# A change to a kernel

A Trainium2 kernel in Tile. Each change is traced through the code before it is run; then its result is given, and at the end why.

## The inputs

From the reference program:

~~~python
D_MODEL = 1024
BATCH = 1
SEQ = 512
DEPTH = 2
N_EVEN = (DEPTH + 1) // 2
N_ODD = DEPTH // 2
EPS = 1e-6
ROPE_THETA = 10000.0
Q_BLOCK = 128
MLA_HEADS = 8
MLA_Q_LORA = 384
MLA_KV_LORA = 256
MLA_NOPE = 64
MLA_ROPE = 32
MLA_V = 64
DIFF_HEADS = 4
DIFF_HD = 64
DIFF_V = 2 * DIFF_HD
A_IN = MLA_Q_LORA + MLA_KV_LORA + MLA_ROPE + 2 * DIFF_HEADS * 2 * DIFF_HD + DIFF_HEADS * DIFF_V
A_MIX = MLA_HEADS * MLA_V + DIFF_HEADS * DIFF_V
SSM_HEADS = 8
SSM_HEADDIM = 64
SSM_INNER = SSM_HEADS * SSM_HEADDIM
SSM_GROUPS = 2
SSM_STATE = 128
SSM_CONV = 4
SSM_CHUNK = 128
SSM_CONV_DIM = SSM_INNER + 2 * SSM_GROUPS * SSM_STATE
HG_HEADS = 4
HG_EXPAND = 128
HG_VDIM = 128
HG_KDIM_TOTAL = HG_HEADS * HG_EXPAND
HG_WIDTH = HG_HEADS * HG_VDIM
HG_CHUNK = 64
S_IN = SSM_INNER + SSM_CONV_DIM + SSM_HEADS + 2 * HG_KDIM_TOTAL + 2 * HG_WIDTH
S_MIX = SSM_INNER + HG_WIDTH
D_FF = -(-8 * D_MODEL // (3 * 256)) * 256
kernel_name = 'hybrid_mla_diffattn_ssd_hgrn2_block'
~~~

## The kernel

This version passes the check below. Parts that the changes do not touch are left out, as marked.

~~~python
import math
from contextlib import ExitStack
import numpy as np
import concourse.bass as bass
import concourse.tile as tile
from concourse import mybir
F32 = mybir.dt.float32
F32R = mybir.dt.float32r
BF16 = mybir.dt.bfloat16
U8 = mybir.dt.uint8
AF = mybir.ActivationFunctionType
ALU = mybir.AluOpType
AX = mybir.AxisListType
P = 128
D = 1024
T = 512
KD = D // P
NB = T // P
# ... lines 19 to 21 left out
EPS = 1e-6
NEG = -3.0e38
LEVELS = [1, 2, 4, 8, 16, 32, 64]
HALVES = [(i + 16) % 32 for i in range(32)]
TURNED = [32 * (i // 16 % 2) + 16 * (i // 32) + i % 16 for i in range(64)]
C_NMIX, C_NFFN, C_NFIN = 0, 16, 32
C_QN, C_KVN, C_CW, C_CB = 40, 43, 45, 77
C_SN, C_GN, C_SUB, C_LB = 85, 89, 90, 91
C_LQ, C_DTB, C_ALOG, C_SD = 99, 355, 363, 371
# ... lines 31 to 42 stand in the diff
H1 = 5
H2 = 520
H3 = 650
H4 = 2500
# ... lines 47 to 50 left out
HC = lambda nc: nc.scalar.copy
NSLOT, NTMP, NRAW, NSPL = 37, 10, 4, 8
# ... lines 53 to 62 left out
def constants():
    c = np.zeros((P, NCON), np.float32)
    i = np.arange(P)
    c[:, K_ID : K_ID + P] = np.eye(P)
    c[:, K_ONE : K_ONE + P] = 1.0
    c[:, K_TRI : K_TRI + P] = i[:, None] <= i[None, :]
    c[:, K_MQ : K_MQ + P] = np.where(i[None, :] <= i[:, None], 0.0, NEG)
    c[:, K_MS : K_MS + P] = np.where(i[None, :] >= i[:, None], 0.0, NEG)
# ... lines 71 to 138 left out
def hooked(gen, hooks):
    for n, step in enumerate(gen):
# ... lines 141 to 143 left out
def begun(gen, n, cost):
    for _ in range(n):
        next(gen)
        yield cost
def drain(gen):
    for _ in gen:
        pass
class Build:
    def __init__(self, nc, tc, a, ctx, dbg=None):
        self.nc, self.tc, self.a, self.dbg = nc, tc, a, dbg
        pool = lambda name, **k: ctx.enter_context(tc.tile_pool(name=name, bufs=1, **k))
        self.cp = pool("consts")
        self.wp = pool("weights")
        self.xp = pool("resid")
        self.sp = pool("slots")
        self.mp = pool("small")
        self.pp = pool("psum", space=bass.MemoryType.PSUM)
        self.n = 0
# ... lines 162 to 168 stand in the diff
                self.groups.append(src[:, e : e + g])
        self.doubled = [self.chunks["lat", 0][0] + i for i in range(2)] + [self.chunks["dt", 0][0] + i for i in range(2)]
        self.raw, self.have, self.fetched, self.cut, self.spent, self.ticks, self.waiting = {}, {}, 0, 0, 0, 0, []
    def name(self, s):
        self.n += 1
        return f"{s}_{self.n}"
    def slot(self, s="t", dt=F32):
        return self.sp.tile([P, T], dt, name=self.name(s), tag="slot", bufs=NSLOT)
    def tmp(self, s="u", dt=F32):
        return self.sp.tile([P, T], dt, name=self.name(s), tag="tmp", bufs=NTMP)
    def small(self, n, s="v", rows=P, bufs=2):
        t = self.mp.tile([P, n], F32, name=self.name(s), tag=f"s_{s}", bufs=1 if n == 32 else bufs)
        return t if rows == P else t[0:rows]
    def keep(self, n, s, dt=F32, rows=P):
        t = self.cp.tile([P, n], dt, name=s, tag=s)
        return t if rows == P else t[0:rows]
    def tables(self):
        self.tc.keep_in_program_order(self.nc.scalar.preload_act_table_set("natural_log_exp_and_others"))
    def bank(self, tag):
        return self.pp.tile([P, T], F32, name=self.name(tag), tag=tag, bufs={"mm": 3, "at": 4, "o": 1}[tag])
    def tap(self, name, ap):
        if self.dbg is not None and name in self.dbg:
            self.nc.sync.dma_start(out=self.dbg[name], in_=ap)
    def weight_order(self):
        a = self.a
        feat = lambda key, n, cs: [(key, c, a[n][c], 2 * D, 512) for c in cs]
# ... lines 195 to 201 stand in the diff
        o += out(0, range(4))
        o += self.ffn_order(0)
        o += feat("xbc", "w_in1", range(4))
        o += [("dt", 0, a["w_dt"], D, 512)]
        o += tok("z") + feat("hq", "w_hq", range(2))
        o += feat("hg", "w_hg", range(2))
        for part in FO:
            o += tok("hi") if part == 2 else feat("hf", "w_hf", (part,))
        o += yout + out(1, range(2))
        o += self.ffn_order(1)
        return o
    def ffn_order(self, l):
        a, o = self.a, []
        for half in range(2):
# ... lines 216 to 227 stand in the diff
        nc = self.nc
        g, c, e = self.pieces[self.cut]
        self.fetch(g + 1)
        raw = self.raw[g][:, c:e]
        hi = self.wp.tile([P, 512], F32R, name=self.name("wh"), tag="wh", bufs=NSPL)[:, 0 : e - c]
        lo = self.wp.tile([P, 512], F32R, name=self.name("wl"), tag="wl", bufs=NSPL)[:, 0 : e - c]
        if self.cut in self.doubled:
            both = lambda t, c: t.rearrange("p (k f) -> p k f", f=P)[:, :, 64 * c : 64 * c + 64]
            nc.scalar.copy(out=both(hi, 0), in_=both(raw, 0))
# ... lines 237 to 243 stand in the diff
        if lo is not None:
            (nc.gpsimd if PL[0] <= self.cut < PL[1] else nc.vector).tensor_tensor(out=lo, in0=raw, in1=hi.bitcast(F32), op=ALU.subtract)
        self.have[self.cut] = hi, lo
        self.cut += 1
        if self.cut == len(self.pieces) or self.pieces[self.cut][0] > g:
            del self.raw[g]
            self.fetch(g + 1 + NRAW)
    def tick(self, now):
# ... lines 252 to 255 left out
        if self.cut < min(self.spent + NSPL, len(self.pieces)) and (self.ticks % 2 or self.cut < now + 4):
            self.cut_one()
    def defer(self, n, f):
        self.waiting.append((self.ticks + n, f))
    def piece(self, p):
        while self.cut <= p:
            self.cut_one()
        return self.have[p]
    def use(self, p):
        while self.spent < p:
            del self.have[self.spent]
            self.spent += 1
    def weights(self, key, c):
        return self.chunks[key, c]
    def mm3(self, out, lh, ll, rh, rl, start, stop):
        mm = self.nc.tensor.matmul
        mm(out, lh, rh, start=start, stop=False)
        mm(out, lh, rl, start=False, stop=False)
        mm(out, ll, rh, start=False, stop=stop)
    def featmajor(self, ps, w, tile, ah, al, ks=None):
        n = len(ah)
        base, width = w
        for k in ks or range(n):
            col = (tile * n + k) * P
            p, o = base + col // width, col % width
            hi, lo = self.piece(p)
# ... lines 282 to 292 left out
    def tokmajor(self, ps, w, ah, al, b):
        n = len(ah)
        blk = slice(b * P, (b + 1) * P)
        for k in range(n):
            p = w[0] + k
            hi, lo = self.piece(p)
            self.mm3(ps, ah[k][:, blk], al[k][:, blk], hi, lo, k == 0, k == n - 1)
            if b == NB - 1:
                self.use(p + 1)
            self.tick(p)
            yield 650
    def tokmajor4(self, key, ah, al, evac):
        w = self.weights(key, 0)
        for b in range(NB):
            ps = self.bank("mm")
            yield from self.tokmajor(ps, w, ah, al, b)
            evac(b, ps)
    def first_tiles(self, w, then, now=None, before=None):
        pa, pb = self.bank("mm"), self.bank("mm")
        most, last = range(KD - 1), range(KD - 1, KD)
        drain(self.featmajor(pa, w, 0, self.ah, self.al, most))
        if before is not None:
            before()
        drain(self.featmajor(pb, w, 1, self.ah, self.al, range(3)))
        row = self.xp.tile([P, T], F32, name=self.name("row"), tag="row")
        rest = self.rstd(self.acc, D, row)
        drain(self.featmajor(pb, w, 1, self.ah, self.al, range(3, KD - 1)))
        drain(self.featmajor(pa, w, 0, self.ah, self.al, last))
        drain(self.featmajor(pb, w, 1, self.ah, self.al, last))
        self.use(w[0] + 4)
        if now is not None:
            now(pa, pb)
        def go():
            rest()
# ... lines 327 to 332 stand in the diff
        nc.scalar.activation(out=r, in_=ln, func=AF.Exp, scale=-0.5)
        nc.vector.tensor_tensor(out=ln, in0=r, in1=r, op=ALU.mult)
        nc.vector.scalar_tensor_tensor(out=ln, in0=ln, scalar=-0.5 * f, in1=v, op0=ALU.mult, op1=ALU.mult)
        nc.vector.scalar_tensor_tensor(out=r, in0=ln, scalar=1.5, in1=r, op0=ALU.add, op1=ALU.mult)
    def rstd(self, acc, n, out, pre=None, post=None, by=1.0):
        nc = self.nc
        stt = nc.vector.scalar_tensor_tensor
        hi, lo = self.tmp("acch", F32R), self.tmp("accl", F32R)
        self.split(hi, lo, acc)
        def rest():
            ps = self.bank("at")
            nc.tensor.matmul(ps, self.onesr, hi, start=True, stop=False)
            nc.tensor.matmul(ps, self.onesr, lo, start=False, stop=True)
            r, u, v = acc, out, ps
            if pre is not None:
                v = self.tmp("rv")
                nc.vector.tensor_tensor(out=v, in0=ps, in1=pre, op=ALU.mult)
            nc.scalar.activation(out=r, in_=v, func=AF.Ln, scale=1.0 / n, bias=self.eps)
            nc.scalar.activation(out=r, in_=r, func=AF.Exp, scale=-0.5)
            stt(out=u, in0=r, scalar=-0.5 / n, in1=r, op0=ALU.mult, op1=ALU.mult)
            stt(out=u, in0=v, scalar=n * EPS, in1=u, op0=ALU.add, op1=ALU.mult)
            stt(out=out, in0=u, scalar=1.5, in1=r, op0=ALU.add, op1=ALU.mult)
            if post is not None:
                stt(out=out, in0=out, scalar=by, in1=post, op0=ALU.mult, op1=ALU.mult)
        return rest
    def tokens(self, row):
        nc = self.nc
        t, r = self.tmp("dg"), self.small(4, "rs", bufs=4)
        split = lambda ap: ap.rearrange("p (b t) -> p b t", b=NB)
        nc.vector.tensor_tensor(out=split(t), in0=split(row), in1=self.ident.unsqueeze(1).broadcast_to([P, NB, P]), op=ALU.mult)
        nc.vector.tensor_reduce(out=r, in_=split(t), axis=AX.X, op=ALU.add)
        return r
    def split(self, hi, lo, src, scale=None):
# ... lines 366 to 372 left out
    def square_into(self, acc, src, first, fast=False):
        nc = self.nc
        if first and fast:
            nc.gpsimd.tensor_tensor(out=acc, in0=src, in1=src, op=ALU.mult)
        elif first:
            nc.scalar.activation(out=acc, in_=src, func=AF.Square)
        else:
            t = self.tmp("sq")
            nc.scalar.activation(out=t, in_=src, func=AF.Square)
            (nc.vector if fast else nc.gpsimd).tensor_tensor(out=acc, in0=acc, in1=t, op=ALU.add)
    def norm_start(self, wcol):
        self.wcol = wcol
        self.acc = self.xp.tile([P, T], F32, name=self.name("acc"), tag="acc")
        if wcol == C_NFIN:
            self.xw = self.xp.tile([P, KD, T], F32, name="xw", tag="xh")
            return
        self.xh = self.xp.tile([P, KD, T], F32R, name=self.name("xh"), tag="xh")
        self.xl = self.xp.tile([P, KD, T], F32R, name=self.name("xl"), tag="xl")
        self.ah = [self.xh[:, k, :] for k in range(KD)]
        self.al = [self.xl[:, k, :] for k in range(KD)]
    def norm_step(self, k, squares=True):
        x = self.x[:, k, :]
        w = self.par[:, self.wcol + k : self.wcol + k + 1]
        if self.wcol != C_NFIN:
            self.split(self.ah[k], self.al[k], x, w)
        if self.wcol == C_NMIX and not squares:
            return
        self.square_into(self.acc, x, k == 0)
        if self.wcol == C_NFIN:
            self.nc.scalar.mul(out=self.xw[:, k, :], in_=x, mul=w)
    def setup(self):
        nc, a = self.nc, self.a
# ... lines 405 to 418 stand in the diff
        self.eps = self.keep(1, "eps")
        nc.gpsimd.tensor_copy(out=self.onesr, in_=self.ones)
        nc.gpsimd.memset(self.eps, EPS)
        self.tri = self.con[:, K_TRI : K_TRI + P]
    def masks(self):
# ... lines 424 to 426 left out
        self.identb = self.keep(P, "identb", BF16)
        self.mqb = self.keep(P, "mqb", BF16)
        self.msb = self.keep(T, "msb", BF16)
        nc.gpsimd.tensor_copy(out=self.identb, in_=self.ident)
        nc.gpsimd.tensor_copy(out=self.mqb, in_=masks[:, 0:P])
        nc.gpsimd.tensor_copy(out=self.msb.rearrange("p (c l) -> p c l", c=4), in_=masks[:, P : 2 * P].unsqueeze(1).broadcast_to([P, 4, P]))
    def table(self, col, n=T, rows=P):
        t = self.tmp("tab")
        self.nc.sync.dma_start(out=t[0:rows, 0:n], in_=self.a["con"][0:rows, col : col + n])
        return t
# ... lines 437 to 455 stand in the diff
        self.dh, self.dl, self.mh, self.ml = [], [], [], []
        def main():
            yield from self.diff_attention()
            del self.dv
            yield from self.latent_attention()
        def fill():
# ... lines 462 to 465 left out
            for c in (0, 1):
                yield lambda: len(self.dh) >= 2 * c + 2
                yield from self.out_part("out0", c, KD, self.dh[2 * c : 2 * c + 2], self.dl[2 * c : 2 * c + 2])
            yield lambda: len(self.mh) >= 2
            yield from self.out_part("out0", 2, KD, self.mh[0:2], self.ml[0:2])
        weave(main(), fill())
        self.norm_start(C_NFFN)
        drain(self.out_part("out0", 3, KD, self.mh[2:4], self.ml[2:4], True))
    def rotary(self, h, c, ps):
        nc = self.nc
        u, sw, o = self.tmp("du"), self.tmp("dsw"), self.tmp("dqk")
        nc.scalar.activation(out=u, in_=ps, func=AF.Identity, scale=1.0 if c else 64.0 ** -0.5)
        nc.vector.stream_shuffle(out=sw, in_=u, mask=HALVES)
        a, b = slice(0, 64), slice(64, P)
        def turn():
            nc.vector.tensor_tensor(out=o, in0=u, in1=self.dtab[0], op=ALU.mult)
            nc.vector.tensor_tensor(out=sw, in0=sw, in1=self.dtab[1], op=ALU.mult)
            if c:
                self.dqk[h, 1] = self.slot("dk")
                nc.gpsimd.tensor_tensor(out=self.dqk[h, 1], in0=o, in1=sw, op=ALU.add)
            else:
                nc.gpsimd.tensor_tensor(out=o, in0=o, in1=sw, op=ALU.add)
        def parts():
            if c == 0:
                t0, t1 = self.slot("dq0"), self.slot("dq1")
                nc.gpsimd.memset(t0[b], 0.0)
                nc.gpsimd.memset(t1[a], 0.0)
                nc.scalar.copy(out=t0[a], in_=o[a])
                nc.scalar.copy(out=t1[b], in_=o[b])
                self.dqk[h, 0] = t0, t1
# ... lines 496 to 502 stand in the diff
                yield from self.featmajor(ps, w, c, self.ah, self.al)
                self.rotary(h, c, ps)
    def latent_projections(self):
        nc, par = self.nc, self.par
        cqh, cql = [self.slot("cqh", F32R) for _ in range(3)], [self.slot("cql", F32R) for _ in range(3)]
        ckh, ckl = [self.slot("ckh", F32R) for _ in range(2)], [self.slot("ckl", F32R) for _ in range(2)]
        accq, acck, kr = self.slot("accq"), self.slot("acck"), self.slot("kr")
        self.ck, self.cq = (ckh, ckl), (cqh, cql)
        self.v = [[self.slot("v")[:, 0:384].rearrange("p (g t f) -> p g t f", t=3, f=64) for _ in range(2)] for _ in range(4)]
        for b in range(NB):
# ... lines 513 to 526 stand in the diff
            nc.gpsimd.tensor_tensor(out=kc, in0=kc, in1=kr, op=ALU.mult)
            nc.vector.tensor_tensor(out=ks, in0=ks, in1=sh, op=ALU.mult)
# ... lines 529 to 542 stand in the diff
            w = self.weights("lat", c)
            for j in (2 * c, 2 * c + 1):
                ps = self.bank("mm")
                yield from hooked(self.featmajor(ps, w, j % 2, self.ah, self.al), hooks.get(j, {}))
                if j == 0:
                    low = self.tmp("krl")
                    nc.scalar.copy(out=low[0:64], in_=ps[64:P])
                    nc.vector.tensor_tensor(out=kr[0:64], in0=low[0:64], in1=ps[0:64], op=ALU.add)
                    nc.scalar.copy(out=kr[64:P], in_=kr[0:64])
                elif j < 3:
                    self.square_into(acck, ps, j == 1)
                    self.split(ckh[j - 1], ckl[j - 1], ps, par[:, C_KVN + j - 1 : C_KVN + j])
                else:
                    self.square_into(accq, ps, j == 3)
                    self.split(cqh[j - 3], cql[j - 3], ps, par[:, C_QN + j - 3 : C_QN + j - 2])
        def values(b, ps):
            for j in range(2):
                src = ps[:, 256 * j : 256 * j + 256].rearrange("p (g t f) -> p g t f", g=2, t=2)
                nc.scalar.activation(out=self.v[b][j][:, :, 0::2, :], in_=src, func=AF.Identity, scale=own["sk"][:, b : b + 1])
# ... lines 562 to 567 left out
    def keys(self, c):
        nc = self.nc
        w, first = self.weights("uk", c), 4 * c
        for j in range(2):
            ps = self.bank("mm")
            yield from self.featmajor(ps, w, j, *self.ck)
# ... lines 574 to 581 stand in the diff
        for j in range(4):
            h = 4 * c + j
            ps = self.bank("mm")
            yield from self.featmajor(ps, w, j, *self.cq)
            q = self.slot("q")
            self.nc.vector.tensor_tensor(out=q, in0=ps, in1=self.qtab[h % 2], op=ALU.mult)
            self.q[h] = q
    def scores(self, s, qb, k, i):
        nc = self.nc
        n = i * P
        if i:
# ... lines 593 to 602 stand in the diff
    def transposed(self, pt, i):
        nc = self.nc
        n = (i + 1) * P
        tp = self.bank("at")
        for j in range(i + 1):
            nc.tensor.transpose(tp[:, j * P : (j + 1) * P], pt[:, j * P : (j + 1) * P], self.ident)
        pT = self.tmp("pT")
        if i % PT:
            nc.scalar.copy(out=pT[:, 0:n], in_=tp[:, 0:n])
# ... lines 612 to 614 left out
    def to_features(self, ot, hi, lo, scale=None):
        tp = self.bank("at")
        for b in range(NB):
            self.nc.tensor.transpose(tp[:, b * P : (b + 1) * P], ot[:, b * P : (b + 1) * P], self.ident)
        self.split(hi, lo, tp, scale)
    def diff_attention(self):
        nc, par = self.nc, self.par
        lam = self.small(1, "lam")
        ex = self.small(2, "ex")
        for j in range(2):
            t = self.small(64, "lq")
            nc.vector.tensor_tensor(out=t, in0=par[:, C_LQ + 128 * j : C_LQ + 128 * j + 64], in1=par[:, C_LQ + 128 * j + 64 : C_LQ + 128 * j + 128], op=ALU.mult)
            nc.vector.tensor_reduce(out=ex[:, j : j + 1], in_=t, axis=AX.X, op=ALU.add)
        nc.scalar.activation(out=ex, in_=ex, func=AF.Exp)
        nc.vector.tensor_tensor(out=lam, in0=ex[:, 1:2], in1=ex[:, 0:1], op=ALU.subtract)
        lam_init = 0.8 - 0.6 * math.exp(-0.3 * 0)
        nlam = self.keep(1, "nlam")
# ... lines 632 to 639 stand in the diff
            nc.vector.tensor_scalar(out=am, in0=am, scalar1=1.0, scalar2=None, op0=ALU.max)
            nc.vector.reciprocal(out=g, in_=am)
            nc.vector.tensor_scalar(out=am, in0=am, scalar1=2.0 ** -64, scalar2=1.0e18, op0=ALU.mult, op1=ALU.min)
            nc.vector.tensor_tensor(out=am, in0=am, in1=am, op=ALU.mult)
            v = self.small(4, "ms")
            nc.vector.tensor_tensor(out=v, in0=g, in1=g, op=ALU.mult)
            nc.vector.tensor_scalar(out=v, in0=v, scalar1=EPS, scalar2=None, op0=ALU.mult)
            yield
            junk = self.tmp("junk")
            for b in range(NB):
                bb = slice(b * P, (b + 1) * P)
                nc.scalar.activation(out=junk[:, bb], in_=oc[:, bb], func=AF.Square, scale=g[:, b : b + 1], accum_out=ss[:, b : b + 1])
            yield
            nc.vector.scalar_tensor_tensor(out=v, in0=ss, scalar=1.0 / P, in1=v, op0=ALU.mult, op1=ALU.add)
            self.root(ri, v, ln)
            nc.vector.tensor_tensor(out=am, in0=am, in1=ss, op=ALU.mult)
            nc.vector.scalar_tensor_tensor(out=am, in0=am, scalar=1.0, in1=g, op0=ALU.is_lt, op1=ALU.mult)
            nc.vector.tensor_tensor(out=ri, in0=ri, in1=am, op=ALU.mult)
            ot = self.tmp("ot")
            nc.vector.tensor_tensor(
                out=ot.rearrange("p (b d) -> p b d", b=4),
                in0=oc.rearrange("p (b d) -> p b d", b=4),
                in1=ri.unsqueeze(2).broadcast_to([P, 4, P]),
# ... lines 663 to 665 left out
            dh, dl = self.slot("dh", F32R), self.slot("dl", F32R)
            self.to_features(ot, dh, dl, sub)
            self.dh.append(dh)
            self.dl.append(dl)
        end = iter(())
        prev = None
        for t in range(17):
            h, i = divmod(t, NB)
            n = (i + 1) * P
# ... lines 675 to 688 stand in the diff
                pv, ph, pi = prev
                pT = self.transposed(pv, pi)
            if t < 16:
                score(1)
            next(end, None)
            yield f
            if prev is not None:
                if pi == 0:
                    ops = self.bank("o")
# ... lines 698 to 722 stand in the diff
        f = F_M
        end = self.end
        lag = []
        for t in range(34):
            if t < 32:
                h, i = divmod(t, NB)
                n = (i + 1) * P
                if i == 0:
                    yield lambda: h in self.q and h in self.k
                    rs = self.small(4, "rsum")
                s = self.bank("at")
                self.scores(s, self.q[h][:, i * P : n], self.k[h], i)
                lag.append([self.softmax(s, n, rs[:, i : i + 1]), rs, h, i])
            next(end, None)
            yield f / 2
            if t >= 2:
                pT, _, vh, vi = lag.pop(0)
                if vh % 2 == vi == 0:
                    ops = self.bank("o")
                two = slice(vh % 2, vh % 2 + 2)
                for j in range(vi + 1):
                    nc.tensor.matmul(
                        ops[:, vi * P : vi * P + P],
# ... lines 746 to 758 left out
            if 1 <= t < 33:
                e = lag[-2] if t < 32 else lag[-1]
                pt, rv, _, ei = e
                ri = self.small(1, "ri", bufs=4)
# ... lines 763 to 771 left out
    def out_part(self, key, c, tiles, ah, al, last=False):
# ... lines 773 to 781 left out
    def out_last(self, key, c, ah, al):
        w = self.weights(key, c)
        ahead = [self.bank("mm" if m < 3 else "at") for m in range(NL)]
        for m, ps in enumerate(ahead):
            drain(self.featmajor(ps, w, m, ah, al, range(1)))
        for m in range(KD):
            ps = ahead[m] if m < NL else self.bank("mm")
            drain(self.featmajor(ps, w, m, ah, al, range(1, 2) if m < NL else range(2)))
# ... lines 790 to 794 left out
    def ffn(self, l, wcol):
        nc = self.nc
        for half in range(2):
            hh, hl = [], []
            def gated(pg, pu, row):
                g, u = self.tmp("g"), self.tmp("uu")
                h, lo = self.slot("hh", F32R), self.slot("hl", F32R)
# ... lines 802 to 809 left out
            for m in range(HFF):
                w = self.weights(f"gu{l}", half * HFF + m)
                if half == m == 0:
                    row = self.first_tiles(w, gated)
                    continue
                pg, pu = self.bank("mm"), self.bank("at" if half == 0 and m == 1 else "mm")
                drain(self.featmajor(pg, w, 0, self.ah, self.al))
                drain(self.featmajor(pu, w, 1, self.ah, self.al))
# ... lines 818 to 833 left out
        self.yh, self.yl, self.oh, self.ol, self.hi, self.f = [], [], [], [], {}, {}
# ... lines 835 to 845 left out
    def conv_projections(self):
        nc, par = self.nc, self.par
        self.xbc = [self.slot("xbc") for _ in range(8)]
        def conv(m, ps, row):
            xp, ac = self.tmp("xp"), self.tmp("ac")
# ... lines 851 to 856 left out
        def first(pa, pb, row):
            conv(0, pa, row)
            conv(1, pb, row)
            self.r1 = self.tokens(row)
        self.row1 = self.first_tiles(self.weights("xbc", 0), first)
        row = self.row1
        for m in range(2, 8):
            ps = self.bank("at" if m == 3 else "mm")
            drain(self.featmajor(ps, self.weights("xbc", m // 2), m % 2, self.ah, self.al))
            conv(m, ps, row)
        ps = self.bank("mm")
        drain(self.featmajor(ps, self.weights("dt", 0), 0, self.ah, self.al))
# ... lines 869 to 874 left out
    def recurrent_fill(self):
        nc = self.nc
        def hi(b, ps):
# ... lines 878 to 904 left out
    def ssd(self):
# ... lines 906 to 908 left out
        ps = self.bank("at")
# ... lines 910 to 922 left out
        nc.vector.reciprocal(out=s1, in_=s1)
# ... lines 924 to 931 left out
        ah, av = self.small(8, "ah"), self.tmp("av")
# ... lines 933 to 938 left out
        ps = self.bank("at")
# ... lines 940 to 949 left out
        ps, pl = self.bank("at"), self.bank("at")
# ... lines 951 to 970 left out
        def group(g):
            hs = slice(4 * g, 4 * g + 4)
            per = lambda t, c: v32(t)[:, c, hs].unsqueeze(2).broadcast_to([P, 4, 64])
            own = {}
            mts, ys, xdts, xsks, xds, prevs = [], {}, {}, {}, {}, {}
            def cb():
                raw, sel = self.tmp("sel"), self.tmp("selr", F32R)
# ... lines 978 to 1035 left out
            def norm(c):
                y = ys[c]
                nc.gpsimd.tensor_tensor(out=y, in0=y, in1=self.zs[c][:, g * 256 : g * 256 + 256], op=ALU.mult)
                ss, ri, v, ln = (self.small(1, s, bufs=4) for s in ("yss", "yri", "yv", "yln"))
# ... lines 1040 to 1063 left out
    def bounds(self):
# ... lines 1065 to 1076 left out
        nc.vector.reciprocal(out=lbm, in_=lbm)
# ... lines 1078 to 1089 left out
        self.lv = self.cp.tile([P, 8, P], U8, name="lv", tag="lv")
# ... lines 1091 to 1093 left out
    def hgrn_head(self, h):
# ... lines 1095 to 1097 left out
        lv = self.lv
# ... lines 1099 to 1117 left out
        def keep(n, m, ps, part):
            def f():
                nc.vector.copy_predicated(
                    sc.rearrange("p (c b two m) -> p c b two m", c=4, two=2, m=m)[:, :, :, part, :],
                    lv[:, n, 0:64].rearrange("p (b m) -> p b m", m=m).unsqueeze(1).broadcast_to([P, 4, 64 // m, m]),
                    ps.rearrange("p c (b m) -> p c b m", m=m),
                )
            late.append(f)
# ... lines 1126 to 1131 left out
        at = lambda m: T - 2 * T // m
        E, mv = self.tmp("E"), self.tmp("mv")
        nc.scalar.activation(out=E, in_=G, func=AF.Exp)
        nc.scalar.copy(out=chunk(mv)[:, :, 0:64], in_=chunk(q)[:, :, 1::2])
        src = G
        for m in LEVELS:
# ... lines 1138 to 1140 left out
            src = out
# ... lines 1142 to 1144 left out
        nc.scalar.copy(out=bl(ks, 1)[:, :, 1, 0], in_=bl(k, 1)[:, :, 1, 0])
        tt(out=bl(qs, 1)[:, :, 0, 0], in0=bl(q, 1)[:, :, 0, 0], in1=bl(E, 1)[:, :, 0, 0], op=ALU.mult)
        tt(out=bl(qs, 1)[:, :, 1, 0], in0=bl(q, 1)[:, :, 1, 0], in1=F[:, 0:256], op=ALU.mult)
        nc.scalar.copy(out=chunk(mv)[:, :, 64:128].rearrange("p c (b m) -> p c b m", m=2), in_=bl(qs, 2)[:, :, 1, :].rearrange("p (c b) m -> p c b m", c=4))
# ... lines 1149 to 1185 left out
        ps, kt = self.bank("at"), self.tmp("kt")
        for c in range(3):
            nc.tensor.transpose(ps[:, c * P : (c + 1) * P], kd[:, c * P : (c + 1) * P], self.ident)
        nc.scalar.copy(out=kt[:, 0:384], in_=ps[:, 0:384])
# ... lines 1190 to 1193 left out
        mm = nc.tensor.matmul
        ps, st = self.bank("at"), self.slot("st")
# ... lines 1196 to 1216 left out
        rest = self.rstd(osq, P, ro)
# ... lines 1218 to 1222 left out
        nc.scalar.copy(out=oh, in_=os_)
# ... lines 1224 to 1227 left out
    def finish(self, w, hh, hl):
# ... lines 1229 to 1233 left out
        sq, out = self.tmp("sq"), self.xp.tile([P, KD, T], F32, name="y", tag="xl")
        def products(c, ps, ks):
            h = halves[c]
            for j in ks:
                hi, lo = self.piece(w[0] + j // 4)
                o = j % 4 * P
                self.mm3(ps[:, h], hi[:, o : o + P], lo[:, o : o + P], hh[j][:, h], hl[j][:, h], j == 0, j == HFF - 1)
        def squares(c, ps):
            h = halves[c]
            x = self.x[:, k, h]
            tt(out=x, in0=x, in1=ps[:, h], op=ALU.add)
            nc.scalar.activation(out=sq[:, h], in_=x, func=AF.Square)
            nc.scalar.mul(out=self.xw[:, k, h], in_=x, mul=wk)
        def scale(c, between):
            ss, v, r, ln = self.bank("at"), self.small(2, "fms"), self.small(2, "frs"), self.small(2, "fln")
# ... lines 1249 to 1256 left out
            nc.vector.tensor_tensor(out=v, in0=v, in1=ss[:, 2:4], op=ALU.add)
            self.root(r, v, ln, 1.0 / D)
            return r
        def spread(r, n):
            ps = [self.bank("at")[:, 0:256] for _ in range(n)]
            for t in ps:
                for b in range(2):
                    nc.tensor.matmul(t[:, b * P : (b + 1) * P], r[:, b : b + 1].broadcast_to([P, P]), self.ident, start=True, stop=True)
            return ps
        def results(c, ps, parts):
            h = halves[c]
            row = self.tmp("row")[:, 0:256]
            for n, (a, b, pool) in enumerate(parts):
                src = (row if pool else ps[0]).unsqueeze(1).broadcast_to([P, b - a, 256])
                (nc.gpsimd if pool else nc.vector).tensor_tensor(out=out[:, a:b, h], in0=self.xw[:, a:b, h], in1=src, op=ALU.mult)
                nc.sync.dma_start(out=self.a["out"][:, a:b, h], in_=out[:, a:b, h])
                if n == 0:
                    nc.scalar.copy(out=row, in_=ps[-1])
        pa, pb = self.bank("mm"), self.bank("mm")
        products(0, pa, range(HFF))
        squares(0, pa)
        products(1, pb, range(Z0))
        r = scale(0, lambda: None)
        products(1, pb, range(Z0, Z1))
        ra = spread(r, 1)
        results(0, ra, [(0, 2, False), (4, 6, True), (2, 4, False), (6, 8, True)])
        products(1, pb, range(Z1, HFF))
        rb = spread(scale(1, lambda: squares(1, pb)), 2)
        results(1, rb, [(0, 2, False), (2, 4, False), (6, 8, True), (4, 6, False)])
# ... lines 1286 to 1293 stand in the diff
        self.ffn(0, C_NMIX + 8)
        self.tap("x1", self.x)
        self.recurrent_layer()
        self.tap("x2", self.x)
        self.ffn(1, C_NFIN)
def layout(inp):
    f = lambda name: np.asarray(inp[name])
    ktile = lambda w: w.reshape(w.shape[0] // P, P, w.shape[1]).transpose(1, 0, 2)
    def chunks(w, n):
        k = ktile(w)
        t = k.reshape(P, k.shape[1], -1, P).transpose(2, 0, 1, 3)
        return np.concatenate([t[i :: n // P][:, :, None] for i in range(n // P)], axis=2).reshape(-1, P, k.shape[1] * n)
    rows = lambda w: ktile(w).reshape(P, -1)
    pairs = lambda w: np.concatenate([chunks(w[i : i + 256], D) for i in range(0, w.shape[0], 256)])
    d = {}
    d["x"] = ktile(f("x")[0].T)
# ... lines 1310 to 1315 stand in the diff
    cols = []
    for h in range(8):
        nope, pe = uq[:, h, :64], uq[:, h, 64:]
        perm = np.concatenate([pe[:, 16:], pe[:, :16]], axis=1)
        cols += [nope, pe, perm] if h % 2 == 0 else [pe, perm, nope]
    d["w_uq"] = chunks(np.concatenate(cols, axis=1), 512)
    ukv = f("a_w_ukv")[0].reshape(256, 8, 128)
    nope, val = ukv[:, :, :64].reshape(256, 512), ukv[:, :, 64:].reshape(256, 512)
    d["w_uv"], d["w_uk"] = rows(val), chunks(nope, 256)
    w = f("a_w_out")[0]
    d["w_out0"] = pairs(np.concatenate([w[512:], w[:512]]))
    w = f("s_w_in")[0]
    z, xbc, dt, hq, hf, hi, hg = np.split(w, np.cumsum([512, 1024, 8, 512, 512, 512]), axis=1)
    d["w_in1"] = chunks(xbc, 256)
    d["w_z"] = rows(z)
    d["w_dt"] = chunks(np.tile(dt, (1, 16)), P)[0]
    d["w_hi"] = rows(hi)
# ... lines 1333 to 1337 left out
    g, u = f("ffn_gate").reshape(2, D, MFF, P), f("ffn_up").reshape(2, D, MFF, P)
    d["w_gu"] = np.stack([chunks(np.concatenate([g[l], u[l]], axis=2).reshape(D, 2 * DFF), 256) for l in range(2)])
    dn = f("ffn_down")
    d["w_down"] = np.stack([np.stack([chunks(dn[l, i : i + DFF // 2], P) for i in (0, DFF // 2)]) for l in range(2)])
    col = lambda v: v.reshape(-1, P).T
    rep = lambda v: np.repeat(v.reshape(1, -1), P, axis=0)
    par = [col(f(n).reshape(-1)) for n in ("norm_mix", "norm_ffn", "norm_final", "a_q_norm", "a_kv_norm", "s_conv_w", "s_conv_b", "s_norm", "h_g_norm", "a_subln", "h_lower_bound")]
# ... lines 1345 to 1361 left out
~~~

## The check

Each version is built for the chip and then run in the instruction-level simulator with its race detector on. The run must end, and the outputs must be finite and agree with the reference within bounds. A version can fail by a data race, a semaphore race, a deadlock, NaN or inf, wrong values, a read of memory that it has not written, or a refusal by the build. The simulator fills memory that was never written with NaN and refuses most reads of bytes that still belong to an earlier tile. Tile gives a tile its slot at its first write; tiles of one tag take their slots in the order in which the code first writes them, while other ready work may be reordered; a deadlock over slots is found when the kernel is built. The race detector takes semaphore waits and drains, with what follows from them, as order. Queue order serves between TensorE's matmuls and transposes, except in the row-tile case below; on another engine it does not order a compute instruction's write after an earlier compute instruction's read, whatever the distance. It also counts as data races, when nothing orders them, two engines on one PSUM bank and 32-partition quadrant, reads included; two matmuls from different row tiles of one tiling mode into one bank and quadrant; and two Pool instructions in which different Q7 cores both read or both write the same 16 partitions, the cores being counted from each operand's start partition. A wait on an engine's compute instruction covers its earlier compute instructions. Most reads of SBUF or PSUM bytes last written under another tensor's name are refused, padding included.

## Change 1, to the kernel above

~~~diff
--- before.py
+++ after.py
@@ -31,12 +31,12 @@
 NPAR = 379
 R0, R1 = 8, 12
 W0 = 5
-PA = 1
 SQ = 2, 6
 SK = 2, 0
 PT = 2
 PL = 16, 72
 KP = 4
+NW = 16
 Z0, Z1 = 3, 9
 F_D, F_M = 1100, 1200
 H0 = 30
@@ -162,7 +162,7 @@
         self.chunks, self.pieces, self.groups = {}, [], []
         for key, c, src, total, width in self.weight_order():
             self.chunks[key, c] = len(self.pieces), width
-            size = 2 * width if self.pieces else width
+            size = width if key == "first" else 2 * width
             for e in range(0, total, size):
                 g = min(size, total - e)
                 self.pieces += [(len(self.groups), 0, min(width, g))] + ([(len(self.groups), width, g)] if g > width else [])
@@ -195,7 +195,7 @@
         tok = lambda key: [(key, 0, a[f"w_{key}"], KD * 512, 512)]
         out = lambda l, cs: [(f"out{l}", c, a[f"w_out{l}"][c], 2 * D, 512) for c in cs]
         yout = [("yout", c, a["w_yout"][c], 2 * D, 512) for c in range(2)]
-        o = feat("dqk", "w_in0", (0,)) + tok("dv") + feat("dqk", "w_in0", (1, 2, 3))
+        o = [("first", 0, a["w_first"], 4 * D, 512)] + tok("dv") + feat("dqk", "w_in0", (2, 3))
         o += [("lat", c, a["w_in0"][4 + c], 2 * D, 512) for c in range(3)]
         uq = [("uq", c, a["w_uq"][c], 1536, 384) for c in range(2)]
         o += [("uv", 0, a["w_uv"], 1024, 512), ("uk", 0, a["w_uk"][0], 512, 512), uq[0], ("uk", 1, a["w_uk"][1], 512, 512), uq[1]]
@@ -216,12 +216,12 @@
             o += [(f"gu{l}", half * HFF + m, a["w_gu"][l, half * HFF + m], 2 * D, 512) for m in range(HFF)]
             o += [(f"dn{l}", half * KD + m, a["w_down"][l, half, m], HFF * P, 512) for m in range(KD)]
         return o
-    def fetch(self, upto):
+    def fetch(self, upto, queue=None):
         while self.fetched < min(upto, len(self.groups)):
             src = self.groups[self.fetched]
             n = src.shape[1]
             raw = self.wp.tile([P, D], F32, name=self.name("wr"), tag="wr", bufs=NRAW)[:, 0:n]
-            self.nc.sync.dma_start(out=raw, in_=src)
+            (queue or self.nc.sync).dma_start(out=raw, in_=src)
             self.raw[self.fetched] = raw
             self.fetched += 1
     def cut_one(self):
@@ -237,7 +237,7 @@
             nc.scalar.copy(out=both(lo, 1), in_=both(raw, 1))
             nc.vector.tensor_tensor(out=both(hi, 1), in0=both(raw, 1), in1=both(lo, 1).bitcast(F32), op=ALU.subtract)
             lo = None
-        elif 0 < self.cut < 6:
+        elif self.cut == 0:
             nc.vector.tensor_copy(out=hi, in_=raw)
         else:
             nc.scalar.copy(out=hi, in_=raw)
@@ -327,6 +327,25 @@
             then(pa, pb, row)
         self.defer(W0, go)
         return row
+    def opening(self, now, then):
+        ps = [self.bank("mm"), self.bank("mm"), self.bank("at"), self.bank("at")]
+        base = self.weights("first", 0)[0]
+        for k in range(KD):
+            hi, lo = self.piece(base + k)
+            self.norm_step(k, False)
+            for j, t in enumerate(ps):
+                o = j * P
+                self.mm3(t, hi[:, o : o + P], lo[:, o : o + P], self.ah[k], self.al[k], k == 0, k == KD - 1)
+            self.square_into(self.acc, self.x[:, k, :], k == 0, True)
+            self.use(base + k + 1)
+        row = self.xp.tile([P, T], F32, name=self.name("row"), tag="row")
+        rest = self.rstd(self.acc, D, row)
+        now(*ps[:2])
+        def go():
+            rest()
+            then(row, *ps[2:])
+        self.defer(W0, go)
+        return row
     def root(self, r, v, ln, f=1.0):
         nc = self.nc
         nc.scalar.activation(out=ln, in_=v, func=AF.Ln, scale=f)
@@ -405,14 +424,18 @@
         self.par = self.keep(NPAR, "par")
         self.con = self.keep(384, "con")
         self.x = self.xp.tile([P, KD, T], F32, name="x", tag="x")
+        self.fetch(1, nc.scalar)
         self.tables()
         dma = nc.sync.dma_start
         dma(out=self.par[:, 0:C_LB], in_=a["par"][:, 0:C_LB])
-        for k, n, g in ((0, 1, 1), (1, 1, 0), (2, 2, 2), (4, 2, 0), (6, 2, 0)):
-            dma(out=self.x[:, k : k + n, :], in_=a["x"][:, k : k + n, :])
-            self.fetch(g)
+        for k in range(KD):
+            dma(out=self.x[:, k, :], in_=a["x"][:, k, :])
+            self.fetch(min(k + 2, NRAW))
         dma(out=self.con, in_=a["con"][:, 0:384])
-        self.fetch(4)
+        idle, ps = self.keep(256, "idle", BF16), self.bank("o")
+        nc.vector.memset(idle, 0.0)
+        for _ in range(NW):
+            nc.tensor.matmul(ps[:, 0:256], idle[:, 0:P], idle, start=True, stop=True)
         self.ident = self.con[:, K_ID : K_ID + P]
         self.ones = self.con[:, K_ONE : K_ONE + P]
         self.onesr = self.keep(P, "onesr", F32R)
@@ -437,19 +460,18 @@
     def attention_layer(self):
         self.k, self.q, self.dqk = {}, {}, {}
         self.dtab = []
-        def first(pa, pb, row):
+        def first(row, pc, pd):
             self.r0 = self.tokens(row)
             for col in (K_DC, K_DS):
                 t, o = self.table(col), self.slot("dtab")
                 self.nc.gpsimd.tensor_tensor(out=o, in0=t, in1=row, op=ALU.mult)
                 self.dtab.append(o)
+            self.rotary(1, 0, pc)
+            self.rotary(1, 1, pd)
         def turn(pa, pb):
             self.rotary(0, 0, pa)
             self.rotary(0, 1, pb)
-        def squares():
-            for k in range(KD):
-                self.square_into(self.acc, self.x[:, k, :], k == 0, k == 0 or k > KP)
-        self.row0 = self.first_tiles(self.weights("dqk", 0), first, turn, squares)
+        self.row0 = self.opening(turn, first)
         self.masks()
         self.dv = [self.slot("dv") for _ in range(4)]
         drain(self.tokmajor4("dv", self.ah, self.al, lambda b, ps: self.nc.scalar.activation(out=self.dv[b], in_=ps, func=AF.Identity, scale=self.r0[:, b : b + 1])))
@@ -496,7 +518,7 @@
         self.defer(R0, turn)
         self.defer(R1, parts)
     def diff_projections(self):
-        for h in range(1, 4):
+        for h in range(2, 4):
             w = self.weights("dqk", h)
             for c in (0, 1):
                 ps = self.bank("mm")
@@ -513,14 +535,27 @@
             for j in range(2):
                 nc.gpsimd.memset(self.v[b][j][:, :, 1, :], 0.0)
         own = {}
+        def scales(acc, n, by):
+            ps = self.bank("at")
+            for b in range(NB):
+                nc.tensor.matmul(ps[:, b : b + 1], acc[:, b * P : (b + 1) * P], self.ones[:, 0:1], start=True, stop=True)
+            v, r, ln = self.small(4, "lv"), self.small(4, "lr", bufs=4), self.small(4, "ll")
+            nc.vector.tensor_tensor(out=ln, in0=self.r0, in1=self.r0, op=ALU.mult)
+            nc.vector.tensor_tensor(out=v, in0=ps[:, 0:4], in1=ln, op=ALU.mult)
+            nc.vector.tensor_scalar(out=v, in0=v, scalar1=n * EPS, scalar2=None, op0=ALU.add)
+            self.root(r, v, ln, 1.0 / n)
+            nc.vector.scalar_tensor_tensor(out=r, in0=r, scalar=by, in1=self.r0, op0=ALU.mult, op1=ALU.mult)
+            return r
+        def spread(r, s):
+            ps, row = self.bank("at"), self.slot(s)
+            for b in range(NB):
+                nc.tensor.matmul(ps[:, b * P : (b + 1) * P], r[:, b : b + 1].broadcast_to([P, P]), self.ident, start=True, stop=True)
+            nc.scalar.copy(out=row, in_=ps)
+            return row
         def scale_kv():
-            own["sq"] = self.slot("r0sq")
-            nc.gpsimd.tensor_tensor(out=own["sq"], in0=self.row0, in1=self.row0, op=ALU.mult)
-            self.rowk = self.slot("rowk")
-            own["restk"] = self.rstd(acck, 256, self.rowk, own["sq"], self.row0)
+            own["sk"] = scales(acck, 256, 1.0)
         def spread_kv():
-            own["restk"]()
-            own["sk"] = self.tokens(self.rowk)
+            self.rowk = spread(own["sk"], "rowk")
             self.kpe, sh = self.slot("kpe"), self.tmp("sh")
             kc, ks = self.table(K_KC), self.table(K_KS)
             nc.vector.stream_shuffle(out=sh, in_=kr, mask=HALVES)
@@ -529,14 +564,13 @@
             nc.vector.tensor_tensor(out=kc, in0=kc, in1=ks, op=ALU.add)
             nc.vector.tensor_tensor(out=self.kpe, in0=kc, in1=self.row0, op=ALU.mult)
         def scale_q():
-            own["rowq"] = self.slot("rowq")
-            own["restq"] = self.rstd(accq, 384, own["rowq"], own["sq"], self.row0, 96.0 ** -0.5)
+            own["sq"] = scales(accq, 384, 96.0 ** -0.5)
         def spread_q():
-            own["restq"]()
+            rowq = spread(own["sq"], "rowq")
             self.qtab = []
             for col in (K_QE, K_QO):
                 t, q = self.table(col), self.slot("qtab")
-                nc.gpsimd.tensor_tensor(out=q, in0=t, in1=own["rowq"], op=ALU.mult)
+                nc.gpsimd.tensor_tensor(out=q, in0=t, in1=rowq, op=ALU.mult)
                 self.qtab.append(q)
         hooks = {3 + SK[0] // 8: {SK[0] % 8: scale_kv}, 4 + SK[1] // 8: {SK[1] % 8: spread_kv}}
         for c in range(3):
@@ -574,8 +608,8 @@
             ka, kb = self.slot("k"), self.slot("k")
             nc.vector.tensor_tensor(out=ka[0:64], in0=ps[0:64], in1=self.rowk[0:64], op=ALU.mult)
             nc.vector.tensor_tensor(out=kb[64:128], in0=ps[64:128], in1=self.rowk[64:128], op=ALU.mult)
-            nc.vector.tensor_copy(out=ka[64:128], in_=self.kpe[64:128])
-            nc.vector.tensor_copy(out=kb[0:64], in_=self.kpe[0:64])
+            nc.scalar.copy(out=ka[64:128], in_=self.kpe[64:128])
+            nc.scalar.copy(out=kb[0:64], in_=self.kpe[0:64])
             self.k[first + 2 * j], self.k[first + 2 * j + 1] = ka, kb
     def queries(self, c):
         w = self.weights("uq", c)
@@ -593,10 +627,12 @@
             nc.tensor.matmul(s[:, 0:n], qb, k[:, 0:n], start=True, stop=True)
         nc.tensor.matmul(s[:, n : n + P], qb, k[:, n : n + P], start=True, stop=False)
         nc.tensor.matmul(s[:, n : n + P], self.identb, self.mqb, start=False, stop=True)
-    def softmax(self, s, n, rsum):
+    def softmax(self, s, n, rsum, less=None):
         nc = self.nc
         nm = self.small(1, "nm", bufs=8)
         nc.vector.tensor_reduce(out=nm, in_=s[:, 0:n], axis=AX.X, op=ALU.max, negate=True)
+        if less is not None:
+            nc.scalar.activation(out=nm, in_=nm, func=AF.Identity, bias=less)
         pt = self.tmp("p")
         nc.scalar.activation(out=pt[:, 0:n], in_=s[:, 0:n], func=AF.Exp, bias=nm, accum_out=rsum)
         return pt
@@ -632,8 +668,10 @@
         nc.vector.tensor_scalar(out=nlam, in0=lam, scalar1=-lam_init, scalar2=None, op0=ALU.add)
         sub = self.keep(1, "sub")
         nc.vector.tensor_scalar(out=sub, in0=par[:, C_SUB : C_SUB + 1], scalar1=1.0 - lam_init, scalar2=None, op0=ALU.mult)
+        less = self.keep(1, "less")
+        nc.vector.tensor_tensor(out=less, in0=nlam, in1=nlam, op=ALU.mult)
+        nc.vector.tensor_scalar(out=less, in0=less, scalar1=1.0e38, scalar2=-math.log(T), op0=ALU.is_gt, op1=ALU.mult)
         f = F_D
-        last = None
         def head_end(h, oc):
             am, g, ss, ri, ln = (self.small(4, s) for s in ("dam", "dg", "dss", "dri", "ln"))
             nc.vector.tensor_reduce(out=am, in_=oc.rearrange("p (b d) -> p b d", b=4), axis=AX.X, op=ALU.max, apply_absolute_value=True)
@@ -675,14 +713,15 @@
             if t < 16:
                 if i == 0:
                     yield lambda: (h, 0) in self.dqk and (h, 1) in self.dqk
-                rs, ri = self.small(2, "rs2", bufs=4), self.small(2, "ri2", bufs=4)
+                    rs = self.small(4, "rsa"), self.small(4, "rsb")
+                ri = self.small(1, "ri2", bufs=4)
                 pts = []
                 def score(c):
                     s = self.bank("at")
                     mm = nc.tensor.matmul
                     mm(s[:, 0:n], self.dqk[h, 0][c][:, i * P : n], self.dqk[h, 1][:, 0:n], start=True, stop=False)
                     mm(s[:, i * P : n], self.identb, self.mqb, start=False, stop=True)
-                    pts.append(self.softmax(s, n, rs[:, c : c + 1]))
+                    pts.append(self.softmax(s, n, rs[c][:, i : i + 1], None if c else less))
                 score(0)
                 yield f
             if prev is not None:
@@ -698,25 +737,24 @@
                 for j in range(pi + 1):
                     nc.tensor.matmul(ops[:, pi * P : pi * P + P], pT[:, j * P : (j + 1) * P], self.dv[j][:, ph * P : (ph + 1) * P], start=j == 0, stop=j == pi)
                 if pi == 3:
-                    oc = self.tmp("oc")
-                    nc.scalar.copy(out=oc, in_=ops)
+                    oc, rn = self.tmp("oc"), self.small(4, "rn")
+                    nc.vector.reciprocal(out=rn, in_=prs)
+                    for b in range(NB):
+                        bb = slice(b * P, (b + 1) * P)
+                        nc.scalar.mul(out=oc[:, bb], in_=ops[:, bb], mul=rn[:, b : b + 1])
                     del self.dqk[ph, 0], self.dqk[ph, 1]
             yield f
             if t < 16:
-                nc.vector.reciprocal(out=ri, in_=rs)
-                nc.vector.tensor_tensor(out=ri[:, 1:2], in0=ri[:, 1:2], in1=nlam, op=ALU.mult)
-                if i % 2 == PA:
-                    nc.scalar.mul(out=pts[1][:, 0:n], in_=pts[1][:, 0:n], mul=ri[:, 1:2])
-                else:
-                    nc.vector.tensor_scalar(out=pts[1][:, 0:n], in0=pts[1][:, 0:n], scalar1=ri[:, 1:2], scalar2=None, op0=ALU.mult)
-                nc.vector.scalar_tensor_tensor(out=pts[0][:, 0:n], in0=pts[0][:, 0:n], scalar=ri[:, 0:1], in1=pts[1][:, 0:n], op0=ALU.mult, op1=ALU.add)
+                nc.vector.reciprocal(out=ri, in_=rs[1][:, i : i + 1])
+                nc.vector.scalar_tensor_tensor(out=ri, in0=ri, scalar=nlam, in1=rs[0][:, i : i + 1], op0=ALU.mult, op1=ALU.mult)
+                nc.vector.scalar_tensor_tensor(out=pts[0][:, 0:n], in0=pts[1][:, 0:n], scalar=ri, in1=pts[0][:, 0:n], op0=ALU.mult, op1=ALU.add)
             next(end, None)
             if prev is not None and pi == 3:
                 end = head_end(ph, oc)
                 next(end)
             yield f
             if t < 16:
-                prev = pts[0], h, i
+                prev, prs = (pts[0], h, i), rs[0]
         self.end = end
     def latent_attention(self):
         nc = self.nc
@@ -1286,8 +1324,6 @@
     def run(self):
         self.setup()
         self.norm_start(C_NMIX)
-        for k in range(KD):
-            self.norm_step(k, False)
         self.attention_layer()
         self.tap("x0", self.x)
         self.bounds()
@@ -1310,6 +1346,7 @@
     w = f("a_w_in")[0]
     cq, ckv, kr, dq, dk, dv = (w[:, i:j] for i, j in ((0, 384), (384, 640), (640, 672), (672, 1184), (1184, 1696), (1696, 2208)))
     dq, dk = (v.reshape(D, 8, 64)[:, :, TURNED].reshape(D, 512) for v in (dq, dk))
+    d["w_first"] = np.concatenate([ktile(v[:, i : i + P])[:, :, None] for i in (0, P) for v in (dq, dk)], axis=2).reshape(P, -1)
     d["w_in0"] = chunks(np.concatenate([*[v[:, i : i + P] for i in range(0, 512, P) for v in (dq, dk)], np.tile(kr, (1, 4)), ckv, cq], axis=1), 256)
     d["w_dv"] = rows(dv)
     uq = f("a_w_uq")[0].reshape(384, 8, 96)
~~~

### Trace

1. The hunks, in order.
- Constants: `PA` goes, `NW = 16` comes.
- Group size: one `width` only for key `"first"`, `2 * width` otherwise.
- `weight_order`: `"first"` (4096 columns, 8 pieces) replaces dqk 0 and 1.
- `fetch` takes a queue; tag `wr`, 4 slots.
- `cut_one`: Vector copy for piece 0 only.
- `opening`: two `mm` banks, two `at` banks, `acc`, `row`.
- `setup`: group 0 on the ACT queue, x in 8 DMAs, `idle`, warm-up matmuls into bank `o`.
- `first` calls `rotary(1, …)`; `diff_projections` starts at h = 2.
- `scales`, `spread`: `at` banks, tags `lv`, `lr`, `ll`, slots `rowk`, `rowq`.
- `keys`: two copies move to ScalarE.
- `softmax(less)`, `less`, `rsa`, `rsb`, `ri2`, `rn`, `prs`.
- `run` loses its `norm_step` loop; `layout` adds `w_first`.

2. Layout. The concatenation has shape [P, 8, 4, 128], so piece k holds q0, k0, q1, k1 of k-tile k. `o = j * P` sends these to `ps[0..3]`. `now(*ps[:2])` turns head 0, and `then(row, *ps[2:])` turns head 1. The declaration of DRAM inputs is left out, so the source of `a["w_first"]` is not printed.

3. Fetch. Group 0 goes first, then `min(k + 2, NRAW)` gives 2, 3, 4, 4, …, 4: groups 0 to 3 in four slots. Cut 0 has g = 0 and `pieces[1][0] = 1 > 0`, so `fetch(5)` takes group 4 into the slot of group 0 after its two readers. Cut 7 fetches up to group 11. `piece(k)` cuts on demand and `use(k + 1)` drops it, so 8 `wh` slots suffice. `par` and `x[:, k]` come by DMA before `norm_step` reads them; `run` calls `norm_start` before `attention_layer`.

4. Warm-up. `memset(idle)` writes all 256 columns before the matmuls read [128,128] and [128,256] bf16 from SBUF. Sixteen full-array matmuls each have `start=True`. Nothing reads `ps`; the next `o` tile, `ops`, follows it in the single slot.

5. Can tag `at` run out? `pc` and `pd` hold two of four slots until `rotary(1, …)` reads them. `rest()` takes a third, read by the Ln and an `stt`. The `now` rotaries read both `mm` banks at once, which frees them for dv.

6. Tag `tmp`, 10 slots, in write order: `sq`×7, `acch` #1, `accl` #2, du #3, dsw #4, du #5, dsw #6. `go` runs at tick 5: `dg` #7, `tab` #8, #9, du #10. The next dsw, #11, reuses one of the slots of `acch`, `accl` or `dg`, whose readers were issued earlier. Then du #12 and dsw #13 follow the same way. Eight tiles are now live. At tick 8 the turns of head 0 write `o` of c = 0 (nine) and `o` of c = 1 (ten). That turn also frees both du, both dsw and the second `o`. Whether `masks` takes a `tmp` is left out; it would sit before `go` with readers that need only constants. The turns of head 1 come near tick 13, with room.

7. Do the turns see `dtab`? `turn` reads `self.dtab[0]` at tick 8, and `go` filled it at tick 5. The two `rotary(1, …)` calls come after the `append` lines. The body of `tick` that runs `waiting` is left out, so how it treats a `defer` made inside `go` is not printed.

8. `acc` in `opening`. At k = 0 GpSimd writes `acc` from `x`, both starting at partition 0, so each Q7 core stays on its own 16 partitions. For k = 1 to 7 ScalarE squares into `sq` and Vector adds. `norm_step(k, False)` returns early for `C_NMIX`, so no square counts twice.

9. `scales`. The matmul takes `acc[:, b*P:(b+1)*P]` as stationary and one fp32 column of ones, giving per-token sums in column b. Each `start=True` clears the bank's written-bits; the Trainium skill, "PSUM — Partial Sum Buffer", states that data is kept, and nothing accumulates here. Only `ps[:, 0:4]`, all written, is read, by one Vector instruction with one PSUM input. `v = S·r0² + n·EPS` and `root` with f = 1/n gives `(v/n)^-0.5`, the old `rstd` value; times `by·r0` matches the old `post`. `ln` is read into `v` before `root` overwrites it, a dependency on one tile that Tile tracks. The hook for `scale_kv` sits in j = 3, after `acck` is complete at j = 2.

10. `spread`. `out[m, n] = Σk r[k, b]·ident[k, n] = r[n, b]`, the scale of token `b*128+n` on every partition; four blocks fill 512 columns. The stationary operand steps partitions in dim 0 and has step 0 in the free dim, in fp32. ScalarE alone reads the bank. `sk` and `sq` take two of four `lr` slots. `own["sq"]` now holds the q scales, and its only printed reader is `spread_q`.

11. `keys`. ScalarE copies `kpe[64:128]` to `ka[64:128]`, SBUF to SBUF; Vector writes `ka[0:64]`. The halves are disjoint and together cover the tile.

12. Algebra. The old value was `p0/s0 + nlam·p1/s1`. The new `pts[0] = p1·(nlam·s0/s1) + p0`, which is s0 times the old value. Rows of `ops` block b are the query tokens of block b, and `rn[:, b] = 1/rs[0][:, b]` restores them. With ordinary λ, `nlam² > 1e38` is 0, so `less` is −0.0 and `nm` is unchanged. Magnitudes grow by at most 512.

13. Is `prs` the right head? At t = 3, `prs` is `rsa` of head 0. At t = 4 `rs` becomes head 1's pair, but `prs` is reassigned only at the end of the trip, so `pi == 3` reads head 0, all four columns written at t = 0 to 3. With 2 slots, head 2 writes at t = 8, after that read. At t = 16 `prs` is head 3 and is set. `ops` is read by four ScalarE multiplies only. The removed `last = None` has no printed user in `diff_attention`.

14. Shifted indices. Pieces before `lat` were 4+8+12 = 24 and are 8+8+8 = 24, so `PL` and `doubled` fall where they did. SBUF gains 512 bytes for `idle` and a few small tags; the total cannot be formed from the printed lines.

15. Weighing. No printed line leads to a race, an unwritten read or a wrong value. The riskiest place is the `tmp` tag at tick 8, ten of ten live, closed by `nc.gpsimd.tensor_tensor(out=self.dqk[h, 1], in0=o, in1=sw, …)` and the multiplies before it, which release five slots without needing another `tmp`. Open risks are SBUF space and the unprinted input declaration. The forecast is a pass.

Verdict before the run: it passes the check (chance of passing: 77 in 100).

### Result

The version produced NaN or inf.

~~~text
NonfiniteError: less_569 has 128 nonfinite elements, 100%
~~~

## Trying a fix

The message names `less_569`, with 128 nonfinite elements: every entry of the [P, 1] tile `less`. Change 1 writes it twice. The second write yields 0 or 1 times `-math.log(T)`, finite for any finite input. The first squares `nlam`, which is `ex[:, 1:2] - ex[:, 0:1] - lam_init`, a difference of two exponentials, with no bound. No message names `nlam`, and the kernel before the change passed with it, so `nlam` is likely finite but above 1.85e19 in magnitude; its fp32 square then passes 3.4e38 and is inf. Every partition holds the same value, hence 100%. A repair that keeps the square and its threshold must keep the square finite and still above 1.0e38 for large magnitudes. Clamping `nlam` to ±1.5e19 first caps it at 2.25e38. Prescaling alone could not cover the whole fp32 range. The other new products have no such square of an unbounded value.

~~~diff
--- before.py
+++ after.py
@@ -670,5 +670,6 @@
         nc.vector.tensor_scalar(out=sub, in0=par[:, C_SUB : C_SUB + 1], scalar1=1.0 - lam_init, scalar2=None, op0=ALU.mult)
         less = self.keep(1, "less")
-        nc.vector.tensor_tensor(out=less, in0=nlam, in1=nlam, op=ALU.mult)
+        nc.vector.tensor_scalar(out=less, in0=nlam, scalar1=1.5e19, scalar2=-1.5e19, op0=ALU.min, op1=ALU.max)
+        nc.vector.tensor_tensor(out=less, in0=less, in1=less, op=ALU.mult)
         nc.vector.tensor_scalar(out=less, in0=less, scalar1=1.0e38, scalar2=-math.log(T), op0=ALU.is_gt, op1=ALU.mult)
         f = F_D
~~~

Below 1.5e19 the clamp changes nothing; above it the square is 2.25e38, finite and over the threshold, so `less` becomes `-log(512)`. Then `rs[0]` is at most about 1 and `ri` at most about `nlam`, while `rn` stays near 512 or below. No tile or bank is added. A fault in the later scaling or a race hidden until now remains possible, but the algebra holds, so a pass is likelier. Chance of passing: 85 in 100.

The patched version passed the check.

The run confirms that `less` is no longer nonfinite and that no other fault shows; the patched version was not run on a chip. The clamp removes the overflow of the intermediate square, but `less` likely ends at the same values with or without it, so in effect the patch mainly quiets the check. The sentence "Prescaling alone could not cover the whole fp32 range" is false: a factor of `2.0 ** -65` before the square keeps every finite `nlam` finite, and the threshold, scaled by `2.0 ** -130`, is still an ordinary fp32 number. It gives up no part of the change and costs one [P, 1] Vector instruction. That "Every partition holds the same value" rests on left-out `par` lines. Comparing a clamped magnitude, without squaring, is another repair.

## Why change 1 failed

The deciding rule comes from the check: an inf on the way fails the run, even if a later comparison absorbs it. Before the change nothing squared `nlam`, and `head_end` still bounds `am` with `2.0 ** -64` and `1.0e18` before its square.

Likely only the checker objects to the final effect: an inf compared with `1.0e38` by ordinary arithmetic gives `-math.log(T)`, the value that the repair produces. This was not run on a chip.

The trace in hindsight. Step 12 fell short: "With ordinary λ, `nlam² > 1e38` is 0, so `less` is −0.0 and `nm` is unchanged." That holds for a small `nlam`, but the step never followed the other branch. The input values are not printed, but the code signalled the range. The `is_gt` fires only for a square above `1.0e38`, and between that threshold and overflow |`nlam`| has less than a factor of two.

Step 15 checked for "a race, an unwritten read or a wrong value" but not for a nonfinite one, so it put the main risk on the `tmp` tag and wrongly forecast a pass. Step 6, with "(ten)", and step 15, with "ten of ten live", also overstate the `tmp` need. The c = 0 `turn` releases its `du` and `dsw` without needing another slot, so nine suffice. The patched version changes only the `less` lines and passes.

To carry over. Under this check an intermediate that a later instruction reads as a float must stay finite, not only the value that is used in the end. When a change adds a guard for large values, follow the branch where the guard fires. Check that whatever the guard computes stays finite there, for example through a clamp or a prescale before a square.
